# A change to a kernel

A Trainium2 kernel in raw Bass. Each change is traced through the code before it is run; then its result is given, and at the end why.

## The inputs

From the reference program:

~~~python
D_MODEL = 1024
BATCH = 1
SEQ = 512
DEPTH = 2
DEC_BATCH = 8
DEC_SEQ = 4
PAST_LEN = 1024
PAGE_SIZE = 128
N_A_LAYERS = DEPTH // 2
N_B_LAYERS = DEPTH - N_A_LAYERS
CHUNK = 128
A_WIDTH = 3 * D_MODEL // 4
A_GROUPS = 4
A_GROUP_DIM = A_WIDTH // A_GROUPS
MEM_TOKENS = 256
MEM_HEADS = 4
MEM_HEAD_DIM = 64
MEM_WIDTH = MEM_HEADS * MEM_HEAD_DIM
HEAD_DIM = 64
NSA_HEADS = A_WIDTH // HEAD_DIM
NSA_KV_HEADS = 4
GQA_GROUP = NSA_HEADS // NSA_KV_HEADS
NSA_WIDTH = NSA_HEADS * HEAD_DIM
KV_WIDTH = NSA_KV_HEADS * HEAD_DIM
N_BRANCH = 3
CMP_BLOCK = 32
CMP_STRIDE = 16
CMP_RATIO = CMP_BLOCK // CMP_STRIDE
CMP_HIDDEN = 2 * HEAD_DIM
SEL_BLOCK = 64
SEL_TOPK = 16
WINDOW = 512
SEL_Q_BLOCK = 32
ROPE_THETA = 500000.0
ROPE_DIM = HEAD_DIM // 4
D_FF = 4 * D_MODEL
DEEPNORM_ALPHA = (2.0 * DEPTH) ** 0.25
DEEPNORM_BETA = (8.0 * DEPTH) ** -0.25
LN_EPS = 1e-5
NEG = -1e30
FORCE_BONUS = 1e4
kernel_name = "yoco_gmlp_nsa_memory_decoder_step"
~~~

The reference program's inputs, by name, type and shape:

~~~text
x_prompt: float32 [1, 512, 1024]
x_sample: float32 [8, 4, 1024]
cache_cmp_kv: float32 [80, 128, 2, 4, 64]
cache_slc_kv: float32 [80, 128, 2, 4, 64]
cache_win_kv: float32 [8, 512, 2, 4, 64]
cache_mem_kv: float32 [2, 8, 256, 2, 4, 64]
page_table: int32 [8, 8]
mem_prompt: float32 [1, 256, 1024]
w_in_a: float32 [1, 1024, 1792]
ln_v_g: float32 [1, 768]
ln_v_b: float32 [1, 768]
w_spatial: float32 [1, 4, 128, 128]
b_spatial: float32 [1, 4, 128]
w_out_a: float32 [1, 1024, 1024]
w_in_b: float32 [1, 1024, 1060]
w_out_b: float32 [1, 1024, 1024]
w_kv_shared: float32 [1024, 1536]
cmp_pe: float32 [32, 2, 64]
w_phi1: float32 [32, 2, 64, 128]
w_phi2: float32 [2, 128, 64]
w_mem_kv: float32 [2, 1024, 512]
ln1_g: float32 [2, 1024]
ln1_b: float32 [2, 1024]
ln2_g: float32 [2, 1024]
ln2_b: float32 [2, 1024]
w_up: float32 [2, 1024, 4096]
w_down: float32 [2, 4096, 1024]
~~~

## The kernel

This version passes the check below. Parts that the changes do not touch are left out, as marked.

~~~python
from contextlib import ExitStack
import numpy as np
import concourse.bass as bass
from concourse import mybir
F32 = mybir.dt.float32
F32R = mybir.dt.float32r
I32 = mybir.dt.int32
ACT = mybir.ActivationFunctionType
ALU = mybir.AluOpType
AX = mybir.AxisListType.X
P = 128
D = 1024
KD = D // P
SEQ, NB, DEC = 512, 8, 4
SAMP = NB * DEC
TOK = SEQ + SAMP
HALF = TOK // 2
NQT = SEQ // P
NT = NQT + 1
AW = 768
KA = AW // P
HD = 64
NH, NG, GQ = 12, 4, 3
FF = 4096
# ... lines 25 to 40 left out
SLOT = 2048
# ... lines 42 to 74 left out
def weight_slots(w):
# ... lines 76 to 82 left out
    def down(m, half, tile):
        rows = m[half * FF // 2:(half + 1) * FF // 2, tile * P:(tile + 1) * P]
# ... lines 85 to 99 left out
IN_B = [(0, 256), (256, 256), (512, 256), (768, 146), (914, 146)]
W_MEM, W_INA, W_OUTA, W_MLP0, W_KV, W_INB, W_OUTB, W_MLP1 = 0, 4, 11, 15, 47, 53, 58, 62
N_SLOTS = 94
T_MEM, T_INA, T_OUTA, T_MLP0 = 0, 8, 22, 30
T_KV = T_MLP0 + 2 * (16 + 8)
T_INB = T_KV + 30
T_OUTB = T_INB + 25
T_MLP1 = T_OUTB + 8
def build(nc, w, o, scratch):
    with ExitStack() as ctx:
# ... lines 110 to 118 left out
        def sem(name):
            return ctx.enter_context(nc.semaphore(name))
        ps = ctx.enter_context(nc.psum_tensor("ps", [P, 8, 512], F32))
        cst = sb("cst", [P, NCONST])
        resid = sb("resid", [P, KD, TOK])
        XPAD = KD * TOK + 96
        x_hi = sb("x_hi", [P, XPAD], F32R)
        x_lo = sb("x_lo", [P, XPAD], F32R)
        w_raw = sb("w_raw", [P, 2, SLOT])
# ... lines 128 to 137 left out
        mean = sb("mean", [P, TOK])
# ... lines 139 to 168 left out
        q_mem = [sb(f"q_mem{i}", [P, NB * P], F32, at=addr[x] + 4 * KA * TOK) for i, x in enumerate(("x_hi", "x_lo"))]
# ... lines 170 to 176 left out
        def x3(t):
            return t[:, 0:KD * TOK].rearrange("p (k t) -> p k t", k=KD)
        ident = cst[:, C_ID:C_ID + P]
        ones = cst[:, C_ONE:C_ONE + P]
        def region(t, at, *shape, parts=P):
            n = int(np.prod(shape))
            v = t[0:parts, at:at + n]
            names = "abcd"[:len(shape)]
            if len(shape) == 1:
                return v
            return v.rearrange(f"p ({' '.join(names)}) -> p {' '.join(names)}",
                               **{x: s for x, s in zip(names[:-1], shape[:-1])})
# ... lines 189 to 192 left out
        split_ready = sem("split_ready")
        tile_done = sem("tile_done")
        read_act = sem("read_act")
# ... lines 196 to 219 left out
        def out_of(t):
            n = sum(x == dve_reads[t] for x in dve_reads[:t + 1])
            return (read_dve if dve_reads[t] else read_act), n
        def load_slot(sp, s, lots):
            for parts, ks, src in lots:
                n = src.shape[-1]
                dst = w_raw[parts, s % 2, 0:slot_k(s) * n].rearrange("p (k c) -> p k c", c=n)
# ... lines 227 to 253 left out
        def feature_tile(pe, par, bank, c0, nk, width, src_hi, src_lo, late=None):
# ... lines 255 to 281 left out
        def pe_token_slot(pe, s, t0, n_tok_tiles, a_hi, a_lo, width):
            pe.wait_ge(split_ready, s + 1)
            wv_hi = w_hi[:, s % 2, 0:KD * width].rearrange("p (k c) -> p k c", c=width)
            wv_lo = w_lo[:, s % 2, 0:KD * width].rearrange("p (k c) -> p k c", c=width)
            for j in range(n_tok_tiles):
                t = t0 + j
                if t >= 2:
                    pe.wait_ge(*out_of(t - 2))
                terms = []
                for k in range(KD):
                    terms += split_terms(a_hi(k, j), a_lo(k, j), wv_hi[:, k, :], wv_lo[:, k, :])
                product(ps[:, 2 * (t % 2), 0:width], terms, tile_done)
# ... lines 294 to 303 left out
        ln_hi = sem("ln_hi")
        ln_lo = sem("ln_lo")
# ... lines 306 to 320 left out
        def pool_sums(pool, src, par, ready, ready_at, ln, step, cols=slice(0, TOK)):
            pool.wait_ge(ready, ready_at)
            pool.wait_ge(sum1_done, sums_at(ln) + step)
            nc.gpsimd.tensor_tensor(sum1[:, cols], sum1[:, cols], src, ALU.add).then_inc(sum1_done, 1)
            pool.wait_ge(sq_ready, sum(LN_STEPS[:ln]) + step + 1)
            pool.wait_ge(sum2_done, sums_at(ln) + step)
            nc.gpsimd.tensor_tensor(sum2[:, cols], sum2[:, cols], sq[:, par, cols], ALU.add).then_inc(sum2_done, 1)
# ... lines 328 to 367 left out
        def half_no(j, half):
            return 16 * j + KD * half
# ... lines 370 to 379 left out
        def half_tile(pe, par, bank, c0, nk, width, src_hi, src_lo, half, midway=None):
# ... lines 381 to 391 left out
        def pe_tail(pe, j):
            tiles, per = tail_tiles(j), TAIL[j] // 2
            last = [W_OUTA + 2, W_MLP0 + 30, W_OUTB + 2, W_MLP1 + 30][j]
            if per == 2:
                nk, width, src_hi, src_lo = KD, 256, xk(x_hi), xk(x_lo)
            else:
                nk, width, src_hi, src_lo = 16, P, lambda k: h_hi[:, k, :], lambda k: h_lo[:, k, :]
            for i, (t, m) in enumerate(tiles):
                if i % per == 0:
                    pe.wait_ge(split_ready, last + i // per + 1)
                if i < 2:
                    pe.wait_ge(*out_of(t - 2))
                half_tile(pe, (last + i // per) % 2, tail_bank(j, i, 0), P * (i % per), nk, width, src_hi, src_lo,
                          0).then_inc(tail_done, 1)
            for i, (t, m) in enumerate(tiles):
# ... lines 407 to 411 left out
                half_tile(pe, (last + i // per) % 2, tail_bank(j, i, 1), P * (i % per), nk, width, src_hi, src_lo, 1,
                          midway).then_inc(tile_done, 1)
# ... lines 414 to 423 left out
        def tail_add(dve, j, i, half):
            t, m = tail_tiles(j)[i]
            r, out = resid[:, m, cols_of(half)], ps[:, tail_bank(j, i, half), 0:HALF]
            if half:
                dve.wait_ge(tile_done, t + 1)
# ... lines 429 to 437 left out
        def act_norm(act, j, half, m):
            cols = cols_of(half)
            act.wait_ge(scaled, KA + half_no(j, half) + m + 1)
            nc.scalar.activation(x_tile(x_hi, m)[:, cols] if j < 3 else resid[:, m, cols], resid[:, m, cols], ACT.Identity,
                                 bias=lnp[:, 16 * j + 8 + m:16 * j + 9 + m]).then_inc(ln_hi, 1)
        def act_tail(act, j):
# ... lines 444 to 466 left out
            if j < 3:
                for m in range(KD):
                    act.wait_ge(ln_lo, half_no(j, 1) + m + 1)
                    r = resid[:, m, cols_of(1)]
                    nc.scalar.activation(r, r, ACT.Identity, bias=lnp[:, 16 * j + 8 + m:16 * j + 9 + m]).then_inc(ln_whole, 1)
        def pool_tail(pool, j):
# ... lines 473 to 475 left out
            for half in range(2):
                pool.wait_ge(mean_ready, stat_no(j, half))
                for m in range(KD):
                    r = resid[:, m, cols_of(half)]
                    nc.gpsimd.tensor_tensor(r, r, mean[:, cols_of(half)], ALU.subtract).then_inc(centred, 1)
# ... lines 481 to 483 left out
            if j < 3:
                for m in range(KD):
                    pool.wait_ge(ln_lo, half_no(j, 0) + m + 1)
                    r = resid[:, m, cols_of(0)]
                    nc.gpsimd.tensor_scalar(r, r, lnp[:, 16 * j + 8 + m:16 * j + 9 + m], None, ALU.add).then_inc(ln_whole, 1)
        def dve_norm(dve, j, half, between=None):
            cols = cols_of(half)
            for m in range(KD + 2):
                if m == 4 and between is not None:
                    between()
                if m < KD:
                    r = resid[:, m, cols]
                    dve.wait_ge(centred, KA + half_no(j, half) + m + 1)
                    nc.vector.scalar_tensor_tensor(out=r, in0=r, scalar=lnp[:, 16 * j + m:16 * j + m + 1],
                                                   in1=rstd[:, cols], op0=ALU.mult, op1=ALU.mult).then_inc(scaled, 1)
                if m >= 2 and j < 3:
                    n = m - 2
                    dve.wait_ge(ln_hi, half_no(j, half) + n + 1)
                    nc.vector.scalar_tensor_tensor(out=x_tile(x_lo, n)[:, cols], in0=resid[:, n, cols],
                                                   scalar=lnp[:, 16 * j + 8 + n:16 * j + 9 + n],
                                                   in1=x_tile(x_hi, n)[:, cols].bitcast(F32), op0=ALU.add,
                                                   op1=ALU.subtract).then_inc(ln_lo, 1)
# ... lines 506 to 527 left out
        MLP_W, MLP_T = (W_MLP0, W_MLP1), (T_MLP0, T_MLP1)
# ... lines 529 to 535 left out
        def pe_mlp(pe, l):
            for h in range(2):
                s0, t0 = MLP_W[l] + 16 * h, MLP_T[l] + 24 * h
                up_read, down_read = out_of(t0)[1], out_of(t0 + 16)[1]
                def up(i, first, last):
# ... lines 541 to 543 left out
                    for e in range(2):
                        pe.wait_ge(split_ready, s0 + e + 1 + 2 * i)
                        for n in range(2):
                            pe.wait_ge(read_act, up_read + 2 * e + n - 2 + 4 * i)
                            feature_tile(pe, (s0 + e) % 2, 2 * ((t0 + n) % 2), P * n, KD, 256, xk(x_hi), xk(x_lo))
                def down(i, first, last):
# ... lines 550 to 552 left out
                    for e in range(2):
                        pe.wait_ge(split_ready, s0 + 8 + e + 1 + 2 * i)
                        pe.wait_ge(read_dve, down_read + e - 2 + 2 * i)
                        if first and e == 1:
                            pe.wait_ge(*out_of(t0 + 15))
# ... lines 558 to 560 left out
                def first_slots():
                    def normed(half, midway=None):
                        par = s0 % 2
                        wv_hi, wv_lo = (x[:, par, :].rearrange("p (k c) -> p k c", c=256) for x in (w_hi, w_lo))
                        for k in range(KD):
                            if midway is not None and k == 4:
                                midway()
                            pe.wait_ge(ln_lo, half_no(2 * l, half) + k + 1)
                            for n in range(2):
# ... lines 570 to 575 left out
                                if half == 1 and k == KD - 1:
                                    mm.then_inc(tile_done, 1)
                    pe.wait_ge(split_ready, s0 + 1)
                    normed(0, lambda: pe_ln_half(pe, 2 * l, 1))
                    pe.wait_ge(split_ready, s0 + 2)
# ... lines 581 to 583 left out
                    for n in range(2):
                        half_tile(pe, (s0 + 1) % 2, 5 + 2 * ((t0 + n) % 2), P * n, KD, 256, xk(x_hi), xk(x_lo),
                                  1).then_inc(tile_done, 1)
                pe.wait_ge(*out_of(t0 - 1))
                each(pe, 4, up, False, h == 0)
                pe.wait_ge(*out_of(t0 + 14))
                pe.wait_ge(h_lo_ready, 32 * l + 16 * h + 13)
                each(pe, 4, down, h == 1, True)
        def act_mlp(act, l):
            for h in range(2):
                s0, t0, q0 = MLP_W[l] + 16 * h, MLP_T[l] + 24 * h, 32 * l + 16 * h
# ... lines 595 to 597 left out
                def up(i, first, last):
                    for e in range(2):
                        if not (first and e == 0):
                            split(i, e, 0, t0 + 2 * e + 4 * i)
                        for n in range(2):
                            t, q = t0 + 2 * e + n, q0 + 2 * e + n
                            act.wait_ge(tile_done, t + 1 + 4 * i)
                            act.wait_ge(sq_h_ready, max(q - 1, 0) + 4 * i)
                            bank = 2 * (t % 2) + (4 if first and e == 1 else 0)
                            nc.scalar.activation(halves(tmp[:, n, :]), ps[:, bank:bank + 2, 0:HALF],
                                                 ACT.Relu).then_inc(read_act, 1)
                            act.wait_ge(read_act, out_of(t)[1] + 4 * i)
                            nc.scalar.activation(h_hi[:, bass.ds(4 * i + 2 * e + n, 1), :], tmp[:, n:n + 1, :],
                                                 ACT.Square).then_inc(h_hi_ready, 1)
                def down(i, first, last):
                    for e in range(2):
                        if not (last and e == 1):
                            split(i, e, 8, t0 + 16 + e + 2 * i)
                        if last:
                            continue
                        if h == 1:
                            t = t0 + 16 + e
                            act_square(act, resid[:, bass.ds(2 * i + e, 1), :], e, read_dve, out_of(t)[1] + 2 * i,
# ... lines 621 to 623 left out
        def dve_mlp(dve, l):
            for h in range(2):
                s0, t0, q0 = MLP_W[l] + 16 * h, MLP_T[l] + 24 * h, 32 * l + 16 * h
# ... lines 627 to 637 left out
                def down(i, first, last):
                    for e in range(2):
# ... lines 640 to 643 left out
                        t = t0 + 16 + e
                        dve.wait_ge(tile_done, t + 1 + 2 * i)
                        r = resid[:, bass.ds(2 * i + e, 1), :].rearrange("p a (h t) -> p (a h) t", h=2)
                        if h == 0:
                            dve.wait_ge(ln_whole, 16 * (2 * l + 1))
                            nc.vector.scalar_tensor_tensor(out=r, in0=r, scalar=ALPHA, in1=pair(t), op0=ALU.mult,
                                                           op1=ALU.add).then_inc(read_dve, 1)
                        else:
                            nc.vector.tensor_tensor(r, r, pair(t), ALU.add).then_inc(read_dve, 1)
                each(dve, 4, up, False, h == 0)
                each(dve, 4, down, h == 1)
        def pool_mlp(pool, l):
            pool_clear_sums(pool, 2 * l + 2)
            for h in range(2):
                t0, q0 = MLP_T[l] + 24 * h, 32 * l + 16 * h
                def up(i, first, last):
                    for e in range(2):
                        for n in range(2):
                            t, q = t0 + 2 * e + n, q0 + 2 * e + n
                            pool.wait_ge(read_act, out_of(t)[1] + 4 * i)
# ... lines 664 to 666 left out
                def down(i, first, last):
                    if last:
                        return
                    for e in range(2):
                        pool_sums(pool, resid[:, bass.ds(2 * i + e, 1), :].rearrange("p a t -> p (a t)"), e,
                                  read_dve, out_of(t0 + 16 + e)[1] + 2 * i, 2 * l + 2, 2 * i + e)
                each(pool, 4, up, False)
                if h == 1:
                    each(pool, 4, down, True)
        def sp_mlp(sp, l):
            m_up, m_down = w["w_up"][l].rearrange("(k p) n -> p k n", p=P), w["w_down"][l]
            for h in range(2):
                s0 = MLP_W[l] + 16 * h
                def up(i, first, last):
                    for e in range(2):
                        s = s0 + e
                        sp.wait_ge(split_ready, s - 1 + 2 * i)
                        dst = w_raw[:, s % 2, :].rearrange("p (k c) -> p k c", c=256)
                        sp.dma_start(dst, m_up[:, :, bass.ds(h * FF // 2 + 256 * e + 512 * i, 256)]).then_inc(raw_in[s % 2], 16)
                def down(i, first, last):
                    for e in range(2):
                        s = s0 + 8 + e
                        sp.wait_ge(split_ready, s - 1 + 2 * i)
                        dst = w_raw[:, s % 2, :].rearrange("p (k c) -> p k c", c=P)
                        rows = m_down[h * FF // 2:(h + 1) * FF // 2, bass.ds(P * e + 2 * P * i, P)]
                        sp.dma_start(dst, rows.rearrange("(k p) n -> p k n", p=P)).then_inc(raw_in[s % 2], 16)
                each(sp, 4, up, False)
                each(sp, 4, down, False)
        def sp_slots(sp, s0, n):
# ... lines 696 to 702 stand in the diff
        more_consts_in = sem("more_consts_in")
        half_in = sem("half_in")
        phi1_in = sem("phi1_in")
        phi1_b_in = sem("phi1_b_in")
        cmp_in = [sem("cmp_in_even"), sem("cmp_in_odd")]
        rows_ready = sem("rows_ready")
        turned = sem("turned")
        turned_act = sem("turned_act")
        turned_dve = sem("turned_dve")
        params_turned = sem("params_turned")
        params_read = sem("params_read")
        hidden = sem("hidden")
        gelued = sem("gelued")
        blocks = sem("blocks")
        blocks_read = sem("blocks_read")
        phi_hi_ready = sem("phi_hi_ready")
        phi_ready = [sem("phi_ready_keys"), sem("phi_ready_values")]
        cmp_raw = [xalt, walt]
        gel = region(arena, 16384, 2, 512)
        pe_row = region(small_rows, 3 * P, P, parts=1)
        phi1_values_in = sem("phi1_values_in")
        pe_rows = region(small_rows, 0, P, parts=32)
        ln_rows = region(small_rows, P, P, parts=76)
        pe_cols = region(small_rows, 2 * P, 32)
        def phi_tiles(t):
            return t[:, :].rearrange("p (l c n) -> p l c n", c=2, n=P)
# ... lines 729 to 731 left out
        def load_phi1(eng, dst, done):
            for e in range(2):
                src = w["w_phi1"].rearrange("(l e) c d n -> e d l c n", e=2)[e]
                for c in range(2):
                    eng.dma_start(dst[HD * e:HD * e + HD, :, c, :], src[:, :, c, :]).then_inc(done, 16)
# ... lines 737 to 775 left out
        def pool_stage0(pool):
            pool.wait_ge(rows_ready, 1)
            for h, done in enumerate((half_in, cmp_in[0])):
# ... lines 779 to 793 left out
        def pe_turn_group(pe, raw, n, n_str, first_wait):
            c, s = n // 8 % 2, n % 8
            at = raw[0:n_str, 0:STRIDE * ROW].rearrange("p (s e x) -> p s e x", s=8, e=2)
# ... lines 797 to 868 left out
        def pe_compress_hidden(pe, q, src, wts, n0, n_seq, n_str):
            for c in range(2):
# ... lines 871 to 876 left out
                for s in range(8):
                    nc.tensor.matmul(out, wts[:, s, c, :], src[:, c, s, :], start=s == 0, stop=False,
                                     skip_group_check=True)
                for s in range(8):
                    nxt = src[:, c, s, :].rearrange("p (a n) -> p a n", n=n_str)[:, :, 1:n_str]
                    mm = nc.tensor.matmul(out1, wts[:, 8 + s, c, :], nxt, start=False, stop=s == 7,
                                          skip_group_check=True)
                mm.then_inc(hidden, 1)
        def act_compress_gelu(act, q, dst, cols, cs=(0, 1)):
# ... lines 886 to 947 left out
        def act_stage0(act):
            def phi(c):
                act.wait_ge(phi1_values_in if c else phi1_in, 32)
                nc.scalar.activation(phi_tiles(phi_hi)[:, :, c, :], phi_tiles(phi_raw)[:, :, c, :], ACT.Copy).then_inc(phi_hi_ready, 1)
# ... lines 952 to 967 left out
        def dve_stage0(dve):
            def phi(c):
                dve.wait_ge(phi_hi_ready, c + 1)
                lo, raw, hi = (phi_tiles(t)[:, :, c, :] for t in (phi_lo, phi_raw, phi_hi))
                nc.vector.tensor_tensor(lo, raw, hi.bitcast(F32), ALU.subtract).then_inc(phi_ready[c], 1)
# ... lines 973 to 986 left out
            nc.vector.tensor_scalar(rows_c[:, 1:4], pages_c[:, 1:4], float(PAGE // STRIDE), cst[:, C_K8:C_K8 + 1],
                                    ALU.mult, ALU.add).then_inc(rows_ready, 1)
# ... lines 989 to 1004 left out
            for q in range(1, 5):
                if q == 4:
                    dve.wait_ge(more_consts_in, 16)
                    dve.wait_ge(pages_in, 16 * (3 + NB))
                    nc.vector.tensor_scalar(rows_s[:, :], pages_s[:, :], float(PAGE // 8), cst[:, C_K16:C_K16 + 1],
                                            ALU.mult, ALU.add).then_inc(rows_ready, 1)
# ... lines 1011 to 1033 left out
        def pool_stage1(pool):
            pool.wait_ge(turned, 48)
            pool.dma_start(x_rows[:, 0:4, :], w["x_prompt"][0].rearrange("(j p) d -> p j d", p=P)).then_inc(rows_in, 16)
            pool.dma_start(x_rows[0:SAMP, 4, :], w["x_sample"].rearrange("b t d -> (b t) d")).then_inc(rows_in, 16)
# ... lines 1038 to 1060 left out
        def act_stage1(act):
            for n in range(10, 14):
                act.wait_ge(x_turned, n + 1)
                k = 4 * (n % 2)
                nc.scalar.activation(m_hi[:, k:k + 4, (n - 10) // 2 * P:((n - 10) // 2 + 1) * P],
                                     ps[:, 4 + n % 4, :].rearrange("p (k m) -> p k m", k=4), ACT.Copy).then_inc(mem_hi_ready, 1)
            for s in range(W_MEM, W_MEM + 4):
# ... lines 1068 to 1071 left out
                if s in (W_MEM + 1, W_MEM + 2):
                    k = s - W_MEM - 1
                    nc.scalar.activation(x3(x_hi)[:, 4 * k:4 * k + 4, :], resid[:, 4 * k:4 * k + 4, :],
                                         ACT.Copy).then_inc(x_hi_ready, 1)
                for j in range(2):
                    t = 2 * s + j
                    act.wait_ge(tile_done, t + 1)
                    nc.scalar.activation(mkv[:, s // 2, j, 256 * (s % 2):256 * (s % 2) + 256],
                                         ps[:, 2 * (t % 2), 0:256], ACT.Copy).then_inc(read_act, 1)
            meet(act, 1)
        def dve_stage1(dve):
# ... lines 1083 to 1098 left out
            nc.vector.memset(x_lo[:, KD * TOK:XPAD].bitcast(F32), 0.0).then_inc(operands_ready, 1)
# ... lines 1100 to 1128 left out
        def pe_att(pe, att, sm, before=no_prep):
            duos = att["duos"]
            for k in range(len(duos) + VALUE_LAG):
# ... lines 1132 to 1153 left out
                if 0 <= v < len(duos) and duos[v]["block"] is None:
# ... lines 1155 to 1164 left out
                    for c in range(chunks):
                        for e in range(2):
                            mm = nc.tensor.matmul(ps[HD * e:HD * e + HD, u["out"] % 2, cols], u["v"](c, e), pt_place(att, u, e)[:, c, :],
                                                  start=u["opens"] and c == 0, stop=u["last"] and c == chunks - 1,
                                                  skip_group_check=True)
                    mm.then_inc(sm["summed"], 1)
        def att_copy(eng, e, att, sm, v):
# ... lines 1172 to 1175 left out
            dst = att["ptc"][u["block"]][:, e, :, :] if u["block"] is not None else \
# ... lines 1177 to 1331 left out
        def act_mem_key(act, M, sm, b):
# ... lines 1333 to 1335 left out
            nc.scalar.activation(M["kt"][:, b % 2, :, :], ps[:, M["key_bank"] + b % 2, :].rearrange("p (t m) -> p t m", t=2),
                                 ACT.Copy).then_inc(sm["kt_ready"], 1)
# ... lines 1338 to 1341 left out
        def act_mem_sums(act, M, sm):
            act.wait_ge(sm["summed"], M["past"]["summed"] + 1)
            nc.scalar.activation(M["sums"][:, 0:8 * P].rearrange("p (b c) -> p b c", b=2), ps[0:8, 0:2, :],
                                 ACT.Copy).then_inc(sm["exp_done"], 1)
        def dve_mem_queries(dve, M, sm):
            dve.wait_ge(sm["q_ready"], M["past"]["q_ready"] + 1)
            for h in range(NG):
                e, tt = h % 2, h // 2
                dst = strided(M["q"][tt][HD * e:HD * e + HD, 0, 4 * h:4 * h + 1], (P + 16, NB), (1, DEC))
# ... lines 1351 to 1431 left out
        def pool_stage2(pool):
# ... lines 1433 to 1438 left out
            pool.wait_ge(*out_of(7))
# ... lines 1440 to 1450 left out
            for m in range(KA):
                nc.gpsimd.tensor_tensor(v_t[:, m, :], v_t[:, m, :], mean[:, :], ALU.subtract).then_inc(centred, 1)
# ... lines 1453 to 1458 left out
        def pe_stage2(pe):
# ... lines 1460 to 1472 left out
            pe.wait_ge(*out_of(T_OUTA - 1))
# ... lines 1474 to 1516 left out
        def act_stage2(act):
            for s in range(W_INA, W_INA + 7):
                act_split(act, s + 1)
                for n in range(2):
                    t = T_INA + 2 * (s - W_INA) + n
                    x = t - T_INA
                    act.wait_ge(tile_done, t + 1)
                    dst = (u_t[:, x, :] if x < KA else v_t[:, x - KA, :] if x < 2 * KA else qm_a[:, x - 2 * KA, :])
                    nc.scalar.activation(halves(dst), pair(t), ACT.Gelu_apprx_tanh if x < 2 * KA else ACT.Copy).then_inc(read_act, 1)
# ... lines 1526 to 1537 left out
            for n in range(KA):
                act.wait_ge(gated, n + 1)
                nc.scalar.activation(x_tile(x_hi, n), u_t[:, n, :], ACT.Copy).then_inc(gated_hi, 1)
# ... lines 1541 to 1544 left out
        def dve_stage2(dve):
# ... lines 1546 to 1557 left out
            dve.wait_ge(*out_of(T_OUTA - 1))
# ... lines 1559 to 1569 left out
            for n in range(10):
# ... lines 1571 to 1573 left out
                width = 512 if part == 0 else AW - 512
                nc.vector.tensor_copy(v_rows[0:m, j, 512 * part:512 * part + width],
                                      ps[0:m, 4 + n % 4, 0:width]).then_inc(vt_read, 1)
# ... lines 1577 to 1607 left out
        def sp_stage2(sp):
            sp.wait_ge(tile_done, tiles_through(W_OUTA - 1))
# ... lines 1610 to 1612 left out
            sp.dma_start(o["gmlp_v"][0].rearrange("b t c -> (b t) c"), v_rows[0:SAMP, 4, :]).then_inc(v_out, 16)
# ... lines 1614 to 1616 left out
        def act_out(act, l):
            s0, t0 = (W_OUTA, T_OUTA) if l == 0 else (W_OUTB, T_OUTB)
# ... lines 1619 to 1625 left out
        def dve_out(dve, l):
            s0, t0 = (W_OUTA, T_OUTA) if l == 0 else (W_OUTB, T_OUTB)
            for s in range(s0, s0 + 2):
                dve_split(dve, s + 1)
                for n in range(2):
                    m = 2 * (s - s0) + n
                    dve.wait_ge(tile_done, t0 + m + 1)
                    if l:
                        dve.wait_ge(ln_whole, 16 * 2)
                    nc.vector.scalar_tensor_tensor(out=halves(resid[:, m, :]), in0=halves(resid[:, m, :]), scalar=ALPHA,
                                                   in1=pair(t0 + m), op0=ALU.mult, op1=ALU.add).then_inc(read_dve, 1)
            dve_split(dve, s0 + 3)
            dve_tail(dve, 2 * l)
        def pool_out(pool, l):
            t0 = T_OUTA if l == 0 else T_OUTB
# ... lines 1641 to 1652 left out
        q_rows = region(arena, 0, 5, AW)
        k_rows = region(arena, 3840, 2, 5, 256)
        v_bank = region(arena, 6400, 5, 2, 256)
        gm = region(arena, 8960, 5, 292)
# ... lines 1657 to 1660 left out
        def q_place(head):
            g, r = divmod(head, GQ)
            return (g // 2 * GQ + r) * 2 + g % 2
        Q_RUNS = [[(0, 3), (3, 1)], [(4, 2), (6, 2)], [(8, 1), (9, 3)]]
        def x_tok(t):
            return lambda k, j: t[:, k * TOK + j * P:k * TOK + (j + 1) * P]
        def rope(dve, v, pitch, heads):
# ... lines 1668 to 1677 left out
            nc.vector.tensor_tensor(b, t[2], t[3], ALU.add).then_inc(roped, 1)
# ... lines 1679 to 1681 left out
        def turn_list():
            def key_groups(br, buf):
                gr = [[(k_rows[:, buf, j, pr * P:(pr + 1) * P], P, j * P) for j in range(NQT)] for pr in range(2)]
                return gr + [[(k_rows[0:SAMP, buf, NQT, pr * P:(pr + 1) * P], SAMP, pr * SAMP) for pr in range(2)]]
            q = [[(q_rows[:, j, x * P:(x + 1) * P], P, j * P) for j in range(NQT)] for x in range(KA)]
            q += [[(q_rows[0:SAMP, NQT, x * P:(x + 1) * P], SAMP, x * SAMP) for x in range(KA)]]
            m = [[(gm[:, j, 36 + tt * P:36 + (tt + 1) * P], P, j * P) for j in range(NQT)] for tt in range(2)]
            m += [[(gm[0:SAMP, NQT, 36 + tt * P:36 + (tt + 1) * P], SAMP, tt * SAMP) for tt in range(2)]]
# ... lines 1690 to 1693 left out
        def pe_turn(pe, x):
            for i, group in enumerate(TURNS[x]):
# ... lines 1696 to 1701 left out
        def act_turned(act, x, dsts):
            for i, (dst, cols) in enumerate(dsts):
# ... lines 1704 to 1706 left out
                if len(dst.shape) == 3:
                    src = src.rearrange("p (a t) -> p a t", t=SAMP)
                nc.scalar.activation(dst, src, ACT.Copy).then_inc(heads_read, 1)
        def key_dsts(br):
            return [(k_t[:, br - 1, pr, 0:SEQ], SEQ) for pr in range(2)] + [(k_t[:, br - 1, :, SEQ:TOK], 2 * SAMP)]
# ... lines 1712 to 1714 left out
        def pe_kv_first(pe):
            def place(p):
                return ps[:, kv_bank(p), 0:256]
            def terms_of(c, j, k):
                wv_hi, wv_lo = (x[:, (W_KV + c) % 2, :].rearrange("p (k c) -> p k c", c=256) for x in (w_hi, w_lo))
                return split_terms(x_tok(x_hi)(k, j), x_tok(x_lo)(k, j), wv_hi[:, k, :], wv_lo[:, k, :])
            def normed(p0, half, midway=None):
                for k in range(KD):
                    if midway is not None and k == 4:
                        midway()
                    pe.wait_ge(ln_lo, half_no(1, half) + k + 1)
                    for p in (p0, p0 + 1):
                        for x, (lhsT, rhs) in enumerate(terms_of(*KV_FIRST[p], k)):
                            mm = nc.tensor.matmul(place(p), lhsT, rhs, start=k == 0 and x == 0, stop=k == KD - 1 and x == 2)
                        if k == KD - 1:
                            mm.then_inc(tile_done, 1)
            def plain(p):
                if p >= 4:
                    pe.wait_ge(*out_of(T_KV + p - 4))
                product(place(p), [y for k in range(KD) for y in terms_of(*KV_FIRST[p], k)], tile_done)
            pe.wait_ge(*out_of(T_KV - 1))
            pe.wait_ge(split_ready, W_KV + 1)
            normed(0, 0, lambda: pe_ln_half(pe, 1, 1))
            pe.wait_ge(split_ready, W_KV + 2)
            plain(2)
            plain(3)
            pe.wait_ge(*out_of(T_KV + 1))
# ... lines 1742 to 1756 stand in the diff
            pe.wait_ge(roped, 4)
            pe_turn(pe, 2)
            pe_turn(pe, 3)
            meet(pe, 3)
        def act_kv(act, p):
# ... lines 1762 to 1767 stand in the diff
                    act_split(act, W_KV + 2)
                act_kv(act, p)
            for c in range(2, 6):
# ... lines 1771 to 1788 stand in the diff
                            to, at = q_place(first), 64 * (first - 4 * c)
                            ins = nc.scalar.activation(strided(q_rows[:, j, to * HD:to * HD + 1], (2 * HD, n), (1, HD)),
                                                       ps[:, 2 * (t % 2), at:at + n * HD].rearrange("p (h d) -> p h d", d=HD),
                                                       ACT.Copy)
                    else:
                        ins = nc.scalar.activation(gm[:, j, 146 * (c - 3):146 * (c - 2)], ps[:, 2 * (t % 2), 0:146], ACT.Copy)
                    ins.then_inc(read_act, 1)
                if c == 0:
                    act_turned(act, 1, key_dsts(2))
                if c == 3:
                    act.wait_ge(*out_of(T_INB + 19))
                    nc.scalar.activation(gm[:, :, 0:36], gm[:, :, 0:36], ACT.Sigmoid).then_inc(gates_ready, 1)
            act_turned(act, 2, [(q_t[:, x, 0:SEQ], SEQ) for x in range(KA)] + [(q_t[:, :, SEQ:TOK], KA * SAMP)])
# ... lines 1802 to 1807 stand in the diff
                if c % 2 == 0:
                    dve.wait_ge(*out_of(T_KV + (5 * c + 4 if c else 6)))
                    rope(dve, k_rows[:, {0: 0, 2: 0, 4: 1}[c], :, :], 256, NG)
            for c in range(4):
                dve_split(dve, W_INB + c + 1)
                if c == 2:
                    dve.wait_ge(*out_of(T_INB + 14))
                    rope(dve, q_rows, AW, NH)
            dve.wait_ge(heads_read, turn_base(2) + KA + 1)
            dve.wait_ge(q_bd_clear, 1)
            for g in range(NG):
                e, pr = g % 2, g // 2
                src = strided(q_t[HD * e:HD * e + HD, pr * GQ, SEQ:SEQ + 1], (DEC, NB), (TOK, GQ), (1, DEC))
                dst = strided(q_bd[HD * e:HD * e + HD, pr, 0, 12 * g:12 * g + 1], (QROWS, NB), (DEC, GQ), (1, DEC))
                nc.vector.tensor_copy(dst, src)
# ... lines 1823 to 1828 stand in the diff
                if kv == 0:
                    pool.wait_ge(roped, br + 1)
                else:
                    pool.wait_ge(*out_of(T_KV + 5 * c + 4))
                src = v_bank[:, :, br - 1, :] if c in (3, 5) else k_rows[:, {0: 0, 1: 1, 2: 0, 4: 1}[c], :, :]
                done = kv_out[c] if c < 2 else outputs
                pool.dma_start(o[names[br] + "_p"].rearrange("(j p) v x -> v p j x", p=P)[kv], src[:, 0:4, :]).then_inc(done, 16)
                if br < 2:
                    dst = o[names[br] + "_s"][:, kv, :]
                    pool.dma_start(dst, src[0:SAMP, NQT, :]).then_inc(done, 16)
                else:
                    for b in range(NB):
                        pool.dma_start(o["win_s"][b, 512 - DEC:512, kv, :], src[DEC * b:DEC * b + DEC, NQT, :]).then_inc(outputs, 16)
            pool.wait_ge(sums_used, sums_used_by(3))
            for b in range(2):
                pool_mem_key(pool, 1, MB, mem_b, b)
            pool.wait_ge(gates_ready, 1)
            pool.dma_start(scratch, gm[0:SAMP, NQT, 0:36]).then_inc(gates_out, 16)
            pool.wait_ge(gates_out, 16)
            for b in range(NB):
                src = bass.AP(scratch.tensor, scratch.offset + DEC * 36 * b, [[3, NH], [36, DEC], [1, 3]])
                pool.dma_start(gs[:, b, :], src).then_inc(gates_in, 16)
            pool.wait_ge(roped, 4)
            for b in range(2, 4):
                pool_mem_key(pool, 1, MB, mem_b, b)
            meet(pool, 3)
        OUT_STAGE3 = 16 * (2 * 2 + 2 * (1 + NB))
# ... lines 1856 to 1879 left out
        s_turned, s_read_a, s_read_d, s_scored, s_max, s_exp, s_normed, s_summed, s_moved, s_sum_turned, s_out = (
            sem(f"s_{x}") for x in ("turned", "read_act", "read_dve", "scored", "max", "exp", "normed",
                                    "summed", "moved", "sum_turned", "out"))
        slc_places = [w_raw[:, :, :].rearrange("p a c -> p (a c)"), xalt[:, 0:4096], xalt[:, 4096:8192]]
# ... lines 1884 to 1889 left out
        p_new = region(walt, 4608, 2, SAMP, parts=QROWS)
# ... lines 1891 to 1894 left out
        pt_n = region(walt, 5248, 2, QROWS, parts=SAMP)
# ... lines 1896 to 1911 left out
        def nsa_att(duos, outs):
            def block_duo(p):
                def scores(bank):
                    for e in range(2):
                        yield (ps[:, bank + e, 0:384].rearrange("p (r i n) -> p r i n", i=NQT, n=32), ident_r,
                               strided(cmp_r[:, 0:1], (0, GQ), (32, NQT), (1, 32)), True, False)
                    for i in range(NQT):
                        for r in range(GQ):
                            at, q = 32 * (NQT * r + i), slice(i * P, (i + 1) * P)
                            for x, (a, b) in enumerate(((q_hi[p][:, r, q], kc_hi[:, p, :]), (q_hi[p][:, r, q], kc_lo[:, p, :]),
# ... lines 1922 to 1949 left out
            def block_values(p, i):
                def values(bank):
                    rows = slice(32 * i, 32 * i + 32)
# ... lines 1953 to 1960 left out
            for p in range(2):
                for i in TILES:
# ... lines 1963 to 1967 left out
                    rows, cols = slice(GQ * p, GQ * p + GQ), slice(i * P, (i + 1) * P)
# ... lines 1969 to 1987 left out
        def act_prep(act, k):
            if k == 0:
                nc.scalar.activation(kc_hi, kc_p[:, :, :], ACT.Copy)
                nc.scalar.activation(ident_r, ident, ACT.Copy)
                nc.scalar.activation(cmp_r, cst[:, C_CMP:C_CMP + P], ACT.Copy).then_inc(prep_hi, 1)
            if k in (5, 6):
                for e in range(2):
                    h = k - 5
                    nc.scalar.activation(halves_r[HD * e:HD * e + HD, h, :, :],
                                         strided(cst[HD * h:HD * h + HD, C_ID:C_ID + 1], (C_CAUS + 384 - C_ID, 2), (1, P)),
                                         ACT.Copy).then_inc(halves_ready, 1)
            for p, x in prep_steps(k):
                hi, raw, _, scale = prep_part(p, x)
                nc.scalar.activation(hi, raw, ACT.Copy, scale=scale).then_inc(prep_hi, 1)
        def dve_prep(dve, k):
# ... lines 2003 to 2005 left out
            for p, x in prep_steps(k):
                hi, raw, lo, scale = prep_part(p, x)
# ... lines 2008 to 2011 left out
        def v_parts(place, rows, n):
            raw, split = (x.rearrange("p (s x) -> p s x", s=n) for x in (place, rows[:, :]))
# ... lines 2014 to 2049 left out
        def pe_stage4(pe):
# ... lines 2051 to 2145 left out
            def values(b):
# ... lines 2147 to 2152 left out
                for c, parts in enumerate(chunks):
                    for x, v in enumerate(parts):
                        nc.tensor.matmul(ps[0:112, 7, at:at + 256], pt_s[:, c, :], v, start=c == 0 and x == 0, stop=False,
                                         skip_group_check=True)
# ... lines 2157 to 2225 left out
        def act_stage4(act):
# ... lines 2227 to 2237 left out
            def move_sums(b):
# ... lines 2239 to 2241 left out
                nc.scalar.activation(sums_s[:, b % 2, :], ps[0:112, 7, 256 * (b % 2):256 * (b % 2) + 256],
                                     ACT.Copy).then_inc(s_moved, 1)
# ... lines 2244 to 2277 left out
        def dve_stage4(dve):
# ... lines 2279 to 2380 left out
            for g in range(NG):
                e, pr = g % 2, g // 2
                src = strided(ps[HD * e:HD * e + HD, 3, 24 * pr + 12 * e:24 * pr + 12 * e + 1], (QROWS, NB), (DEC, GQ), (1, DEC))
                dst = strided(o_s[HD * e:HD * e + HD, pr * GQ, 0:1], (DEC, NB), (SAMP, GQ), (1, DEC))
# ... lines 2385 to 2523 left out
~~~

## The check

Each version is built for the chip and then run in the instruction-level simulator with its race detector on. The run must end, and the outputs must be finite and agree with the reference within bounds. A version can fail by a data race, a semaphore race, a deadlock, NaN or inf, wrong values, a read of memory that it has not written, or a refusal by the build. The simulator fills memory that was never written with NaN and refuses most reads of bytes that still belong to an earlier tile. The race detector takes semaphore waits and drains, with what follows from them, as order. Queue order serves between TensorE's matmuls and transposes, except in the row-tile case below; on another engine it does not order a compute instruction's write after an earlier compute instruction's read, whatever the distance. It also counts as data races, when nothing orders them, two engines on one PSUM bank and 32-partition quadrant, reads included; two matmuls from different row tiles of one tiling mode into one bank and quadrant; and two Pool instructions in which different Q7 cores both read or both write the same 16 partitions, the cores being counted from each operand's start partition. A wait on an engine's compute instruction covers its earlier compute instructions. Most reads of SBUF or PSUM bytes last written under another tensor's name are refused, padding included.

## Change 1, to the kernel above

~~~diff
--- before.py
+++ after.py
@@ -696,7 +696,11 @@
             for s in range(s0, s0 + n):
                 if s >= 2:
                     sp.wait_ge(split_ready, s - 1)
+                if W_KV + 4 <= s < W_INB + 7:
+                    sp.wait_ge(tile_done, T_KV + 5 * (s - 2 - W_KV) + 1)
                 load_slot(sp, s, slots[s])
+        x_whole = sem("x_whole")
+        rows_clear = sem("rows_clear")
         small_in = sem("small_in")
         pages_in = sem("pages_in")
         first_page_in = sem("first_page_in")
@@ -1742,15 +1746,31 @@
             normed(4, 1)
             for p in range(6, 10):
                 plain(p)
+        x_samples = region(mean, 0, KD, SAMP)
+        def quarters(width):
+            return [(g, c, min(c + -(-width // 4), width)) for g, c in enumerate(range(0, width, -(-width // 4)))]
+        def pe_samples_slot(pe, s, t, width):
+            pe.wait_ge(*out_of(t - 2))
+            raw = w_raw[:, s % 2, 0:KD * width].rearrange("p (k c) -> p k c", c=width)
+            for k in range(KD):
+                for g, c0, c1 in quarters(width):
+                    mm = nc.tensor.matmul(ps[SAMP * g:SAMP * g + SAMP, 2 * (t % 2), 0:c1 - c0], x_samples[:, k, :], raw[:, k, c0:c1],
+                                          start=k == 0, stop=k == KD - 1, skip_group_check=True)
+            mm.then_inc(tile_done, 1)
+        def pe_rows_slot(pe, s, t0, width):
+            pe.wait_ge(split_ready, s + 1)
+            pe_samples_slot(pe, s, t0, width)
+            pe_token_slot(pe, s, t0 + 1, NQT, x_tok(x_hi), x_tok(x_lo), width)
         def pe_stage3(pe):
             pe_kv_first(pe)
+            pe.wait_ge(x_whole, 1)
             for c in range(2, 6):
-                pe_token_slot(pe, W_KV + c, T_KV + 5 * c, 5, x_tok(x_hi), x_tok(x_lo), 256)
+                pe_rows_slot(pe, W_KV + c, T_KV + 5 * c, 256)
                 if c == 3:
                     pe.wait_ge(roped, 2)
                     pe_turn(pe, 0)
             for c in range(5):
-                pe_token_slot(pe, W_INB + c, T_INB + 5 * c, 5, x_tok(x_hi), x_tok(x_lo), IN_B[c][1])
+                pe_rows_slot(pe, W_INB + c, T_INB + 5 * c, IN_B[c][1])
                 if c == 0:
                     pe.wait_ge(roped, 3)
                     pe_turn(pe, 1)
@@ -1762,6 +1782,11 @@
             c, j = KV_FIRST[p]
             act.wait_ge(tile_done, T_KV + p + 1)
             nc.scalar.activation(k_rows[:, c, j, :], ps[:, kv_bank(p), 0:256], ACT.Copy).then_inc(read_act, 1)
+        def act_samples_slot(act, t, width, place):
+            act.wait_ge(tile_done, t + 1)
+            for g, c0, c1 in quarters(width):
+                ins = nc.scalar.activation(place(c0, c1), ps[SAMP * g:SAMP * g + SAMP, 2 * (t % 2), 0:c1 - c0], ACT.Copy)
+            ins.then_inc(read_act, 1)
         def act_stage3(act):
             for p in range(2, 10):
                 if p == 7:
@@ -1771,18 +1796,26 @@
                 act_split(act, W_KV + c + 1)
                 if c in (2, 4):
                     act.wait_ge(kv_out[0 if c == 2 else 1], 32)
-                for j in range(5):
-                    t = T_KV + 5 * c + j
+                rows = v_bank[:, :, c // 2 - 1, :] if c in (3, 5) else k_rows[:, {0: 0, 1: 1, 2: 0, 4: 1}[c], :, :]
+                act_samples_slot(act, T_KV + 5 * c, 256, lambda c0, c1: rows[0:SAMP, NQT, c0:c1])
+                for j in range(NQT):
+                    t = T_KV + 5 * c + 1 + j
                     act.wait_ge(tile_done, t + 1)
-                    dst = v_bank[:, j, c // 2 - 1, :] if c in (3, 5) else k_rows[:, {0: 0, 1: 1, 2: 0, 4: 1}[c], j, :]
-                    nc.scalar.activation(dst, ps[:, 2 * (t % 2), 0:256], ACT.Copy).then_inc(read_act, 1)
+                    nc.scalar.activation(rows[:, j, :], ps[:, 2 * (t % 2), 0:256], ACT.Copy).then_inc(read_act, 1)
                 if c == 3:
                     act_turned(act, 0, key_dsts(1))
             for c in range(5):
                 if c < 4:
                     act_split(act, W_INB + c + 1)
-                for j in range(5):
-                    t = T_INB + 5 * c + j
+                if c == 0:
+                    act.wait_ge(rows_clear, 2)
+                if c < 3:
+                    act_samples_slot(act, T_INB + 5 * c, 256, lambda c0, c1: q_rows[0:SAMP, NQT, q_place(4 * c + c0 // HD) * HD:
+                                                                                    (q_place(4 * c + c0 // HD) + 1) * HD])
+                else:
+                    act_samples_slot(act, T_INB + 5 * c, 146, lambda c0, c1: gm[0:SAMP, NQT, 146 * (c - 3) + c0:146 * (c - 3) + c1])
+                for j in range(NQT):
+                    t = T_INB + 5 * c + 1 + j
                     act.wait_ge(tile_done, t + 1)
                     if c < 3:
                         for first, n in Q_RUNS[c]:
@@ -1802,6 +1835,9 @@
             act_turned(act, 3, [(qm_b[:, x, 0:SEQ], SEQ) for x in range(2)] + [(qm_b[:, :, SEQ:TOK], 2 * SAMP)])
             meet(act, 3)
         def dve_stage3(dve):
+            dve.wait_ge(ln_lo, half_no(1, 1) + KD)
+            nc.vector.tensor_tensor(x_samples, x3(x_hi)[:, :, SEQ:TOK].bitcast(F32), x3(x_lo)[:, :, SEQ:TOK].bitcast(F32),
+                                    ALU.add).then_inc(x_whole, 1)
             for c in range(6):
                 if c:
                     dve_split(dve, W_KV + c + 1)
@@ -1823,6 +1859,9 @@
             meet(dve, 3)
         def pool_stage3(pool):
             nc.gpsimd.memset(q_bd[:, :, :, :], 0.0).then_inc(q_bd_clear, 1)
+            pool.wait_ge(tile_done, T_KV)
+            nc.gpsimd.memset(q_rows[:, NQT, :], 0.0).then_inc(rows_clear, 1)
+            nc.gpsimd.memset(gm[:, NQT, 0:36], 0.0).then_inc(rows_clear, 1)
             names = ("cmp", "slc", "win")
             for c in range(6):
                 br, kv = c // 2, c % 2
~~~

### Trace

1. The hunks in order.
- `sp_slots`: a `tile_done` wait for slots 51 to 59; new semaphores `x_whole` and `rows_clear`.
- PE: `x_samples` is 256 words of `mean`; `quarters`, `pe_samples_slot` and `pe_rows_slot` are new. Per slot, tile t0 is now the sample tile and t0+1..t0+4 are the prompt tiles.
- ACT: `act_samples_slot` writes only partitions 0:32 of row NQT in `k_rows`, `v_bank`, `q_rows` and `gm`; ACT waits `rows_clear` at 2.
- DVE: one add into `x_samples`, incrementing `x_whole`.
- Pool: two memsets, of `q_rows[:, NQT, :]` and `gm[:, NQT, 0:36]`, after `tile_done >= T_KV`.

2. SP wait, with T_KV = 30+48 = 78 and T_INB = 108. PE now reads `w_raw` directly, so may a load overwrite it? Slot 51 shares parity with slot 49 (c=2); the wait is 78+5*2+1 = 89, meaning tile 88, the sample tile of c=2, is done. Slot 55 reuses slot 53 (INB c=0): 78+30+1 = 109, tile 108. Slot 59 reuses slot 57 (INB c=4): 78+50+1 = 129, tile 128 = T_INB+20. Slots 49 and 50 replace slots 47 and 48, which no sample matmul reads. Each reuse is covered, since the increment rides on the last sample matmul and TensorE completes matmuls in order.

3. Could this wait make a cycle? ACT at c=3 runs `act_split(act, W_KV + 4)` before reading tile 93. That split needs load 51, which needs tile 88 done. Tile 88 needs `split_ready` 50, `x_whole` and `out_of(86)`; ACT performs the reads p=2..9 and the split of slot 49 before the c loop finishes with it. At INB c=0, the split of slot 54 needs tile 103, whose own slot 52 was split while ACT was in c=4. At INB c=3 the split of slot 57 needs load 57, which waits 78+40+1 = 119: tile 118, the c=2 sample tile. Each load waits on a tile one slot behind the consumer, so no cycle forms.

4. Does PE see the raw data? `pe.wait_ge(split_ready, s + 1)` precedes it. The split bodies are left out, but the low part must be made from the raw slot, so its completion follows the load's full count. The layout used, `(k c)` with c = width, is the one `load_slot` writes and `w_hi` is viewed in.

5. `x_samples` occupies `mean` columns 0:256. Who last reads `mean`? Pool's subtracts, each incrementing `centred`; `dve_norm` waits on `centred` before each scale. The new `dve.wait_ge(ln_lo, half_no(1, 1) + KD)` is 16+8+8 = 32, after every half-1 scale, so all Pool reads of `mean` precede. `x_hi` columns 512:544 come from ACT, with `ln_hi` waited before each `ln_lo`. `x_lo` is DVE's own output, and the `ln_lo` wait makes it visible; the Trainium skill warns that DRAIN alone would not. PE waits `x_whole`. The count of 32 comes from DVE's earlier tail, so DVE cannot block on itself.
Whether another tensor overlays `mean` during stage 3 lies in left-out allocation lines.

6. PSUM. Width 256 gives four runs of 64; width 146 gives step 37: (0,37), (37,74), (74,111), (111,146). Outputs start at partitions 0, 32, 64, 96, with K=128 and M=32, all float32. Do four interleaved groups in one bank destroy each other? By the Trainium skill's PSUM page, `first_mm` clears bank × written quadrants, and M=32 writes exactly one quadrant per group. They are independent. All use the full row extent, so no differing row tiles meet. Column starts 0/32/64/96 are the ones the TensorE page allows.

7. Bank reuse: tile 88 uses bank 0 after `out_of(86)`; tile 89 in `pe_token_slot` waits `out_of(87)`; tile 90 waits `out_of(88)`, whose `read_act` increment is on ACT's fourth quadrant copy and covers the first three. Tile 93 waits `out_of(91)`. Five increments per slot are kept, so `out_of(T_KV + 5c + 4)`, `T_INB + 14` and `T_INB + 19` still mean the whole slot was read.

8. ACT copies from partition 96 to partition 0. Is a shifted start legal? `act_prep` already copies `cst[HD*h...]` to `halves_r[HD*e...]` with h different from e, and 32 partitions from 96 stay in range. Shapes: `q_rows` takes 64 columns at `q_place(4c+g)`; c0//HD gives 0..3. `gm` takes c0:c1 within 146. The lambdas are called at once, so captured `c` and `rows` are current. The sample rows b*t land on partitions 0..31 as before.

9. Partitions 32:128 of row NQT no longer get tile data. Who reads them?
- `rope(dve, q_rows, AW, NH)`: covered by the memset of all 128 partitions.
- Sigmoid on `gm[:, :, 0:36]`: covered by the second memset.
- `rope` on `k_rows` buffers 0 and 1: `act_kv` writes `k_rows[:, c, j, :]` with all partitions. The ten KV_FIRST pairs appear to be c=0,1 by j=0..4 (the c loop starts at 2), so both buffers are filled under the arena's name.
- `v_bank`: printed DMAs read `src[0:SAMP, NQT, :]` only. Stage-4 readers of it are partly left out.
- Turn groups read `0:SAMP` for row NQT.

10. `k_rows` buffer 0, partitions 32+, is roped at c=0 and again at c=2. Are those DVE accesses ordered? Pool waits `roped` 1, issues the DMA into `kv_out[0]`, ACT waits 32 on it and increments `read_act`, and DVE waits that through `out_of(T_KV + 14)`. The chain is complete.

11. Memsets against earlier tenants of the arena. By size, `gel` ends at 17408 = 2*16*544, suggesting `h_hi` and `h_lo` share it; the line is left out. `tile_done >= 78` covers every MLP 0 matmul, and PE had waited for the DVE low parts before them. Against later writes: ACT waits `rows_clear` 2 before touching `q_rows` or `gm`, and Pool's later `gm` DMA follows `gates_ready`. DVE gets the memset through `read_act`. Both memsets start at partition 0 and write disjoint bytes. The single wait asks for the final count from one engine, so no other increment can meet it.

12. End of stage: PE's reads of `x_samples` and raw slots end before `meet(pe, 3)`; stage 4's reuse of `w_raw` in `slc_places` comes after it, as far as printed lines show.

13. Weighing. Arithmetic improves or is equal: full float32 products replace three-term splits. The riskiest new access is PE's direct read of `w_raw`, closed by `sp.wait_ge(tile_done, T_KV + 5 * (s - 2 - W_KV) + 1)`; next is the partly written row NQT, closed by the two memsets. Remaining doubt is the builder's view of a 32-column output at partition 96 and the unseen overlays. The forecast is a pass.

Verdict before the run: it passes the check (chance of passing: 77 in 100).

### Result

The version passed the check. It also gave the right result on a Trainium2 chip.

## Why change 1 passed

A near version failed with a data race:

~~~text
RaceCondition: Single-core race (core 0)
READ(x_lo_52) without proper synchronization with prior op WRITE(x_lo_52) which is DVE instruction #570, but this READ is only synchronized with DVE instructions through #569.
[cut]
~~~

From that version to this one:

~~~diff
--- before.py
+++ after.py
@@ -701,4 +701,5 @@
                 load_slot(sp, s, slots[s])
         x_whole = sem("x_whole")
+        rows_clear = sem("rows_clear")
         small_in = sem("small_in")
         pages_in = sem("pages_in")
@@ -1807,4 +1808,6 @@
                 if c < 4:
                     act_split(act, W_INB + c + 1)
+                if c == 0:
+                    act.wait_ge(rows_clear, 2)
                 if c < 3:
                     act_samples_slot(act, T_INB + 5 * c, 256, lambda c0, c1: q_rows[0:SAMP, NQT, q_place(4 * c + c0 // HD) * HD:
@@ -1833,4 +1836,5 @@
             meet(act, 3)
         def dve_stage3(dve):
+            dve.wait_ge(ln_lo, half_no(1, 1) + KD)
             nc.vector.tensor_tensor(x_samples, x3(x_hi)[:, :, SEQ:TOK].bitcast(F32), x3(x_lo)[:, :, SEQ:TOK].bitcast(F32),
                                     ALU.add).then_inc(x_whole, 1)
@@ -1856,4 +1860,7 @@
         def pool_stage3(pool):
             nc.gpsimd.memset(q_bd[:, :, :, :], 0.0).then_inc(q_bd_clear, 1)
+            pool.wait_ge(tile_done, T_KV)
+            nc.gpsimd.memset(q_rows[:, NQT, :], 0.0).then_inc(rows_clear, 1)
+            nc.gpsimd.memset(gm[:, NQT, 0:36], 0.0).then_inc(rows_clear, 1)
             names = ("cmp", "slc", "win")
             for c in range(6):
~~~

The place most easily broken is the new add at the top of `dve_stage3`. It reads columns `SEQ:TOK` (512 to 543) of `x_hi` and `x_lo`. The last writer of `x_lo` there is also DVE: the `n = 7` `scalar_tensor_tensor` of `dve_norm` for `j = 1`, half 1, whose columns are 272 to 543. The read therefore takes the tail of what was just written.

`dve.wait_ge(ln_lo, half_no(1, 1) + KD)` keeps it right. The count is 16 + 8 + 8 = 32, reached only by that last `ln_lo` increment. The value is complete before the add starts, and DVE waits on work it has already issued, so it cannot block.

The near version has no such wait. Its message says the read of `x_lo` is synchronized with DVE only through #569 while #570 wrote it. The message names no source lines; #570 is likely the `n = 5` `ln_lo` operation, the first one after the last scale, and the reader the `x_samples` add.

The message reports the missing order, and the rule stands in the Trainium skill's VectorE page: the DRAIN after each op does not make a same-engine read-after-write safe, and on trn2 a read of a just-written tail was measured stale. The near version was not run on a chip as far as is shown.

The write into `mean` was already ordered after Pool's subtracts by `dve_norm` itself: each half-1 scale waits on Pool's `centred` before the add is issued.

The trace in hindsight. The forecast was right. Step 5 decided it: it recounted 32, gave the wait as what makes `x_lo` visible, and cited that DRAIN alone would not. Step 13 ranked the `w_raw` read as riskiest and did not list the `x_lo` read, though the near run failed there.

Recounted: SP waits of 89, 109 and 129 for slots 51, 55 and 59; tile 103 for load 54; tile 118 for load 57; runs of 37, 37, 37 and 35 in a width of 146.

Step 4 (split bodies), step 5 (what overlays `mean`), step 9 (`KV_FIRST`, later `v_bank` readers) and step 11 (the arena's earlier tenants) rested partly on left-out lines. The pass settles the builder's acceptance of outputs at partition 96 and raises no fault from unseen overlays.

To carry over. When a new VectorE instruction reads what an earlier VectorE instruction wrote, look for a semaphore wait from which that last writer's completion follows, such as one whose count includes its increment, or for an explicit drain; queue order and the flush after each VectorE op do not supply it.
